# Four-layer transformer with conv-pool mixer, routed experts, biased attention and feed-forward

A Trainium2 kernel in Tile, and a series of changes to it. Each change is traced through the code, then its result is given.

`build` runs two A layers (a convolution and pooling mixer, then routed experts), a final norm, and two B layers (feed-forward, two-branch attention, feed-forward) over 256 tokens whose residual stays in SBUF as `self.x`. Most matmuls use operands split into a high and a low F32R part, and `mm3` sums three of their products in PSUM; ScalarE and VectorE evacuate the results. Modulation rows are accumulated by `ada_piece` on VectorE and broadcast over partitions by a ones matmul in `ada_finish`. Large intermediates share the seven slots of tag `b8`, weight pieces pass through `raw`, `whi` and `wlo`, and PSUM tiles rotate through `acc`, `mm` and `ms`. Tile derives every semaphore and slot release from the accesses, and a runtime `If` in `moe` handles a group that has more than 128 tokens.

## The inputs

The reference program's inputs, by name, type and shape:

~~~text
x: float32 [1, 256, 1024]
c: float32 [1, 1024]
mixer_norm_g: float32 [2, 1024]
w_ada: float32 [2, 1024, 6144]
b_ada: float32 [2, 6144]
w_in: float32 [2, 1024, 3584]
conv_w: float32 [2, 31, 512]
conv_b: float32 [2, 512]
conv_ln_g: float32 [2, 512]
conv_ln_b: float32 [2, 512]
w_conv_out: float32 [2, 512, 1024]
b_conv_out: float32 [2, 1024]
pool_w: float32 [2, 4, 128, 256]
pool_scale: float32 [2, 1024]
w_out: float32 [2, 1024, 1024]
ffn_norm_g: float32 [2, 1024]
w_router_group: float32 [2, 1024, 4]
b_router_group: float32 [2, 4]
w_router_expert: float32 [2, 1024, 32]
b_router_expert: float32 [2, 32]
w_expert_gate: float32 [2, 32, 1024, 256]
w_expert_up: float32 [2, 32, 1024, 256]
w_expert_down: float32 [2, 32, 256, 1024]
final_norm_g: float32 [1024]
c_2: float32 [1, 1024]
rel_bias_2: float32 [32, 16]
ada_w_2: float32 [2, 1024, 9216]
ada_b_2: float32 [2, 9216]
norm_pre_2: float32 [2, 3, 1024]
norm_post_2: float32 [2, 3, 1024]
ffn_w_gate_2: float32 [2, 2, 1024, 2816]
ffn_w_up_2: float32 [2, 2, 1024, 2816]
ffn_w_down_2: float32 [2, 2, 2816, 1024]
mix_w_in_2: float32 [2, 1024, 2304]
mix_b_in_2: float32 [2, 2304]
mix_w_out_2: float32 [2, 1024, 1024]
attn_sinks_2: float32 [2, 8]
group_gain_2: float32 [2, 1024]
~~~

## The kernel

This version passes the check below. Parts that the changes do not touch are left out, as marked.

~~~python
import math
from contextlib import ExitStack
import numpy as np
import concourse.bass as bass
import concourse.tile as tile
from concourse import mybir
F32 = mybir.dt.float32
F32R = mybir.dt.float32r
I32 = mybir.dt.int32
AF = mybir.ActivationFunctionType
ALU = mybir.AluOpType
PSUM = bass.MemoryType.PSUM
DRAM = bass.MemoryType.DRAM
P = 128
D = 1024
S = 256
EPS = 1e-6
DFF = 2816
NH = DFF // P
KC = 31
NEG = -1e30
def piece_index():
    idx, n = {}, 0
    def add(*key):
        nonlocal n
        idx[key] = n
        n += 1
# ... lines 28 to 55 left out
IDX, NPIECE = piece_index()
SWA_PERM = np.concatenate([np.r_[j * 64:(j + 1) * 64, (4 + j) * 64:(5 + j) * 64] for j in range(4)])
def kt_view(w):
    k, n = w.shape
    return w.reshape(k // P, P, n).transpose(1, 0, 2)
def col_view(v):
    return v.reshape(-1, P).T
COLS_A = dict(convw=(0, 4 * KC), convb=(124, 4), lng=(128, 4), lnb=(132, 4), bco=(136, 8), psc=(144, 8), br=(152, 1))
NCA = 153
COLS_B = dict(bq=(0, 4), bk=(4, 1), bv=(5, 1), bqb=(6, 4), bkb=(10, 4), gain=(14, 8))
NCB = 22
def t5_bucket_np(n):
    n = np.maximum(n, 0)
    nf = np.maximum(n, 1).astype(np.float32)
    large = 16 + (np.log(nf / np.float32(16)) / np.float32(math.log(8.0)) * np.float32(16)).astype(np.int32)
    return np.where(n < 16, n, np.minimum(large, 31))
def consts():
    cc = np.zeros((P, 128 * 2 + 512 + 4 + 8 + 4), np.float32)
    cc[:, 0:128] = np.eye(P)
    cc[:, 128:256] = np.arange(P)[:, None] < np.arange(P)[None, :]
    cc[:, 256:768] = np.arange(512)[None]
    cc[:, 768:772] = 4 - np.arange(4)[None]
    cc[:, 772:780] = 8 - np.arange(8)[None]
    cc[:, 780:784] = np.arange(P)[:, None] + 128 * np.arange(4)[None]
    rc = np.zeros((1, 4 * S), np.float32)
    for g in range(4):
        rc[0, g * S:(g + 1) * S] = 1.0 / np.minimum(np.arange(1, S + 1), 2 << g)
    i = np.arange(384)
    dist = 255 - i
    e = (t5_bucket_np(dist)[None] == np.arange(32)[:, None]).astype(np.float32)
    mk = np.zeros((1, 768), np.float32)
    mk[0, :384] = np.where((dist >= 0) & (dist < 128), 0.0, NEG)
    mk[0, 384:] = np.where(dist >= 0, 0.0, NEG)
    return cc, rc, e, mk
def layout(a):
    a = {k: np.asarray(v) for k, v in a.items()}
    w = np.empty((NPIECE, P, 2048), np.float32)
    def put(src, *key):
        w[IDX[key]] = src.reshape(P, 2048)
    for l in range(2):
        for nm, arr, nv in (("adaA", a["w_ada"][l], 6), ("adaB", a["ada_w_2"][l], 9)):
            kt = kt_view(arr)
# ... lines 98 to 134 left out
    cb = np.zeros((2, P, NCB), np.float32)
    def put_col(dst, table, name, val):
        o, n = table[name]
        dst[:, o:o + n] = val
# ... lines 139 to 153 left out
    wr = np.stack([np.concatenate([kt_view(a["w_router_group"][l]), kt_view(a["w_router_expert"][l])], axis=2)
                   .reshape(P, 8 * 36) for l in range(2)])
    cc, rc, e, mk = consts()
    f = np.ascontiguousarray
    return dict(
# ... lines 159 to 164 left out
        bvb=f(a["mix_b_in_2"][:, 1792:]), sinks=f(a["attn_sinks_2"][:, [0, 4, 1, 5, 2, 6, 3, 7]]),
        rel=f(a["rel_bias_2"][:, [0, 4, 1, 5, 2, 6, 3, 7] + list(range(8, 16))]),
        cc=cc, rc=rc, e=e, mk=mk,
    )
class Program:
    def __init__(self, ctx, tc, aps):
        self.ctx, self.tc, self.nc, self.aps = ctx, tc, tc.nc, aps
        p = lambda name, bufs, **k: ctx.enter_context(tc.tile_pool(name=name, bufs=bufs, **k))
        self.cpool = p("const", 1)
        self.raw = p("raw", 5)
        self.hl = p("hl", 3)
        self.b8 = p("b8", 7)
        self.rows = p("rows", 4)
        self.sm = p("sm", 2)
        self.acc = p("acc", 4, space=PSUM)
        self.mm = p("mm", 3, space=PSUM)
        self.ms = p("ms", 1, space=PSUM)
        self.dram = p("dram", 1, space=DRAM)
        self.setup()
    def big(self, shape, dt=F32, name="big"):
        return self.b8.tile(shape, dt, tag="b8", name=name)
    def parts(self, *shapes, dt=F32, name="parts"):
        t = self.b8.tile([P, 2176], dt, tag="b8", name=name)
        out, o = [], 0
        for s in shapes:
            n = int(np.prod(s))
            v = t[:, o:o + n]
            out.append(v.rearrange("p (a b) -> p a b", a=s[0]) if len(s) == 2 else v)
            o += n
        assert o <= 2176
        return out
    def t2(self, shape, name, dt=F32):
        return self.sm.tile(shape, dt, tag="t2", name=name, bufs=4)
    def t1(self, shape, name, dt=F32):
        return self.sm.tile(shape, dt, tag="t1", name=name, bufs=4)
    def ahl(self, shape):
        return [self.sm.tile(shape, F32R, tag=n, name=n, bufs=2) for n in ("ahi", "alo")]
    def pacc(self, shape, name="pacc"):
        return self.acc.tile(shape, F32, tag="acc", name=name)
    def pmm(self, shape, name="pmm"):
        return self.mm.tile(shape, F32, tag="mm", name=name)
    def pms(self, shape, name="pms"):
        return self.ms.tile(shape, F32, tag="ms", name=name)
    def small(self, shape, tag, dt=F32, bufs=None):
        return self.sm.tile(shape, dt, tag=tag, name=tag, **({"bufs": bufs} if bufs else {}))
    def bcast(self, row, n, dst):
        self.nc.gpsimd.dma_start(dst, bass.AP(tensor=row.tensor, offset=row.offset, ap=[[0, P], [1, n]]))
    def setup(self):
        nc, c = self.nc, self.cpool
        cc = c.tile([P, 784], F32, name="cc")
        nc.sync.dma_start(cc, self.aps["cc"])
        self.ident = cc[:, 0:128]
        self.tri = cc[:, 128:256]
        self.iota = cc[:, 256:768]
        self.w4 = cc[:, 768:772]
        self.w8 = cc[:, 772:780]
        self.icol = cc[:, 780:784]
        self.x = []
        for t in range(2):
            xt = c.tile([P, D], F32, name=f"x{t}")
            nc.sync.dma_start(xt, self.aps["x"][t * P:(t + 1) * P])
            self.x.append(xt)
        self.ones = c.tile([P, P], F32, name="ones")
        nc.vector.memset(self.ones, 1.0)
        self.ones_r = c.tile([P, P], F32R, name="ones_r")
        nc.scalar.copy(self.ones_r, self.ones)
        self.o512 = c.tile([P, P], F32, name="o512")
        nc.vector.memset(self.o512, 1.0 / 512)
        self.mhalf = c.tile([P, 1], F32, name="mhalf")
        nc.vector.memset(self.mhalf, -0.5)
        self.eps = c.tile([P, 1], F32, name="eps")
        nc.vector.memset(self.eps, EPS)
        cv = c.tile([P, 16], F32, name="cv")
        nc.sync.dma_start(cv, self.aps["cvec"])
        self.cact = c.tile([P, 16], F32, name="cact")
        nc.scalar.activation(self.cact, cv, AF.Silu)
    def piece(self, *key):
        t = self.raw.tile([P, 2048], F32, tag="raw", name="raw")
        self.nc.sync.dma_start(t, self.aps["w"][IDX[key]])
        return t
    def split_piece(self, raw, n=2048):
        hi = self.hl.tile([P, 2048], F32R, tag="whi", name="whi")
        lo = self.hl.tile([P, 2048], F32R, tag="wlo", name="wlo")
        self.nc.scalar.copy(hi[:, :n], raw[:, :n])
        self.nc.vector.tensor_tensor(lo[:, :n], raw[:, :n], hi[:, :n].bitcast(F32), ALU.subtract)
        return hi, lo
    def weights(self, *key, k):
        hi, lo = self.split_piece(self.piece(*key))
        v = lambda t: t.rearrange("p (k n) -> p k n", k=k)
        return v(hi), v(lo)
    def mm3(self, out, a, b, start, stop):
        nc = self.nc
        nc.tensor.matmul(out, a[0], b[0], start=start, stop=False)
        nc.tensor.matmul(out, a[1], b[0], start=False, stop=False)
        nc.tensor.matmul(out, a[0], b[1], start=False, stop=stop)
    def ada_piece(self, blk, l, m, j):
        nc = self.nc
        if j == 0:
            acc = self.rows.tile([P, D], F32, tag="adaacc", name="adaacc", bufs=2)
            nc.gpsimd.memset(acc, 0.0)
            src = self.aps["ba"][l * 6 + m] if blk == "A" else self.aps["bb"][l * 9 + m]
            nc.gpsimd.dma_start(acc[0:1], bass.AP(tensor=src.tensor, offset=src.offset, ap=[[D, 1], [1, D]]))
            self.ada_acc[blk, l, m] = acc
        acc = self.ada_acc[blk, l, m]
        raw = self.piece("ada" + blk, l, m, j)
        o = 0 if blk == "A" else 8
        for t in range(2):
            k = o + 2 * j + t
            nc.vector.scalar_tensor_tensor(acc, raw[:, t * D:(t + 1) * D], self.cact[:, k:k + 1], acc,
                                           op0=ALU.mult, op1=ALU.add)
    def ada_finish(self, blk, l, m):
        nc = self.nc
        acc = self.ada_acc.pop((blk, l, m))
        out = self.rows.tile([P, D], F32, tag="mod", name=f"mod{m}", bufs=4)
        kind = m % 3
        g = None
        if blk == "A":
            if kind == 1:
                g = self.aps["mng" if m == 1 else "fng"][l]
        elif kind:
            g = self.aps["npre" if kind == 1 else "npost"][l * 3 + m // 3]
        if g is not None:
            self.bcast(g, D, out)
        for h in range(2):
            s = slice(h * 512, (h + 1) * 512)
            hi = self.rows.tile([P, 512], F32R, tag="adahi", name="adahi", bufs=1)
            lo = self.rows.tile([P, 512], F32R, tag="adalo", name="adalo", bufs=1)
            nc.scalar.copy(hi, acc[:, s])
            nc.vector.tensor_tensor(lo, acc[:, s], hi.bitcast(F32), ALU.subtract)
            ps = self.pms([P, 512], "adaps")
            nc.tensor.matmul(ps, self.ones_r, hi, start=True, stop=False)
            nc.tensor.matmul(ps, self.ones_r, lo, start=False, stop=True)
            if g is None:
                nc.scalar.copy(out[:, s], ps)
            elif kind == 1:
                nc.vector.scalar_tensor_tensor(out[:, s], ps, 1.0, out[:, s], op0=ALU.add, op1=ALU.mult)
            else:
                nc.vector.scalar_tensor_tensor(out[:, s], ps, 1.0 if m == 5 else 0.5, out[:, s], op0=ALU.mult,
                                               op1=ALU.mult)
        self.mod[blk, l, m] = out
    ada_acc, mod = {}, {}
    def ada(self, blk, l, m):
        for j in range(4):
            self.ada_piece(blk, l, m, j)
        self.ada_finish(blk, l, m)
    def ada_steps(self, blk, l, ms):
        for m in ms:
            for j in range(4):
                self.ada_piece(blk, l, m, j)
                if j == 3:
                    self.ada_finish(blk, l, m)
                yield
    def rstd(self, ss, n, scale, tag="rs"):
        nc = self.nc
        ms = self.small([P, n], tag + "m")
        nc.vector.tensor_scalar(ms, ss, scale, EPS, op0=ALU.mult, op1=ALU.add)
        r = self.small([P, n], tag)
        nc.gpsimd.tensor_tensor(r, ms, self.mhalf[:, 0:1].to_broadcast([P, n]), ALU.pow)
        return r
    def rstd_map(self, var):
        nc = self.nc
        vs = self.t1([P, S], "vs")
        nc.scalar.activation(vs, var, AF.Sqrt, bias=self.eps)
        rs = self.t1([P, S], "lnrs")
        nc.vector.reciprocal(rs, vs)
        return rs
    def norm_row(self, t, h, G, sh):
        nc, x = self.nc, self.x[t]
        ss = self.small([P, 1], "ss")
        nc.scalar.activation(h, x, AF.Square, accum_out=ss)
        r = self.rstd(ss, 1, 1.0 / D)
        if sh is None:
            nc.vector.scalar_tensor_tensor(h, x, r, G, op0=ALU.mult, op1=ALU.mult)
            return
        nc.vector.scalar_tensor_tensor(h, x, r, G, op0=ALU.mult, op1=ALU.mult)
        nc.vector.tensor_tensor(h, h, sh, ALU.add)
    def transposed_split(self, t, h, hi, lo):
        nc = self.nc
        for q in range(2):
            ps = self.pmm([P, 4, P], "trp")
            for j in range(4):
                k = 4 * q + j
                nc.tensor.transpose(ps[:, j], h[:, k * P:(k + 1) * P], self.ident)
            d = (slice(None), slice(4 * q, 4 * q + 4), slice(t * P, (t + 1) * P))
            nc.scalar.copy(hi[d], ps)
            nc.vector.tensor_tensor(lo[d], ps, hi[d].bitcast(F32), ALU.subtract)
    def norm_T(self, G, sh):
        h = self.big([P, 2, D], name="hnat")
        hi = self.big([P, 8, S], F32R, name="hThi")
        lo = self.big([P, 8, S], F32R, name="hTlo")
        for t in range(2):
            self.norm_row(t, h[:, t], G, sh)
            self.transposed_split(t, h[:, t], hi, lo)
        return hi, lo
    def mixer_a(self, l, bg):
        nc = self.nc
        cols = self.cpool.tile([P, NCA], F32, tag="colsA", name="colsA")
# ... lines 362 to 367 left out
        def proj(j):
            w = self.weights("win", l, j, k=8)
            ps = self.pmm([P, 2, S], "projps")
            for f in range(2):
                for k in range(8):
                    self.mm3(ps[:, f], [t[:, k, f * P:(f + 1) * P] for t in w], (hi[:, k], lo[:, k]),
                             k == 0, k == 7)
            return ps
# ... lines 376 to 397 left out
        for t in (u, sa, sb):
            nc.gpsimd.memset(t[:, :, 0:16], 0.0)
        for j in range(2):
            ps = proj(4 + j)
            nc.scalar.copy(u[:, 2 * j:2 * j + 2, 16:], ps)
            next(bg, None)
        rc = self.rows.tile([P, 4, S], F32, tag="mod", name="rc", bufs=4)
        self.bcast(self.aps["rc"], 4 * S, rc.rearrange("p a b -> p (a b)"))
        nc.vector.tensor_tensor(sa[:, :, 16:], u[:, :, 16:], u[:, :, 15:271], ALU.add)
        nc.vector.tensor_tensor(sb[:, 1:, 16:], sa[:, 1:, 16:], sa[:, 1:, 14:270], ALU.add)
# ... lines 408 to 412 left out
        for j in range(4):
            ps = proj(10 + j)
            nc.scalar.activation(gate[1][:, 2 * j:2 * j + 2], ps, AF.Sigmoid)
            next(bg, None)
        phi, plo = self.parts((4, S), (4, S), dt=F32R, name="poolhl")
        nc.scalar.copy(phi, pd)
        nc.vector.tensor_tensor(plo, pd, phi.bitcast(F32), ALU.subtract)
        mean = self.pms([P, S], "mean")
        for c in range(4):
            nc.tensor.matmul(mean, self.o512, cacc[:, c], start=c == 0, stop=c == 3)
        for c in range(4):
            nc.vector.tensor_tensor(cacc[:, c], cacc[:, c], mean, ALU.subtract)
        var = self.pms([P, S], "var")
        for c in range(4):
            sq = self.t1([P, S], "lnsq")
            nc.scalar.activation(sq, cacc[:, c], AF.Square)
            nc.tensor.matmul(var, self.o512, sq, start=c == 0, stop=c == 3)
        rs = self.rstd_map(var)
        nc.vector.tensor_tensor(cacc, cacc, rs[:, None, :].to_broadcast([P, 4, S]), ALU.mult)
        chi, clo = self.parts((4, S), (4, S), dt=F32R, name="convhl")
        for c in range(4):
            nc.scalar.activation(cacc[:, c], cacc[:, c], AF.Silu, bias=col("lnb", c), scale=col("lng", c))
        nc.scalar.copy(chi, cacc)
        nc.vector.tensor_tensor(clo, cacc, chi.bitcast(F32), ALU.subtract)
        pwr = self.raw.tile([P, 2048], F32, tag="raw", name="raw")
        nc.sync.dma_start(pwr[:, :1024], self.aps["pw"][l])
        pw = [t[:, :1024].rearrange("p (k n) -> p k n", k=4) for t in self.split_piece(pwr, 1024)]
        mhi = self.big([P, 8, S], F32R, name="mhi")
        mlo = self.big([P, 8, S], F32R, name="mlo")
        for j in range(4):
            if j % 2 == 0:
# ... lines 444 to 446 left out
            for f in range(2):
                fo = (2 * (j % 2) + f) * P
                for k in range(4):
                    self.mm3(pa[:, f], [t[:, k, fo:fo + P] for t in wc], (chi[:, k], clo[:, k]), k == 0, k == 3)
                self.mm3(pb[:, f], [t[:, j, f * P:(f + 1) * P] for t in pw], (phi[:, j], plo[:, j]), True, True)
            m1 = self.t2([P, 2, S], "m1")
            m2 = self.t2([P, 2, S], "m2")
            for f in range(2):
                ft = 2 * j + f
# ... lines 456 to 459 left out
            nc.vector.tensor_tensor(m1, m1, m2, ALU.add)
            d = slice(2 * j, 2 * j + 2)
            nc.scalar.copy(mhi[:, d], m1)
            nc.vector.tensor_tensor(mlo[:, d], m1, mhi[:, d].bitcast(F32), ALU.subtract)
        self.out_proj("wout", l, mhi, mlo, lambda ps, t: self.add_gated(ps, t, self.mod["A", l, 2]))
# ... lines 465 to 477 left out
    def add_gated(self, ps, t, g):
        nc = self.nc
        for h in range(2):
            s = slice(h * 512, (h + 1) * 512)
            tmp = self.t2([P, 512], "tmp")
            nc.vector.tensor_tensor(tmp, ps[h], g[:, s], ALU.mult)
            nc.vector.tensor_tensor(self.x[t][:, s], self.x[t][:, s], tmp, ALU.add)
    def moe(self, l, bg):
# ... lines 486 to 491 left out
        hd = self.dram.tile([S, D], F32, name=f"hd{l}")
        wr = self.cpool.tile([P, 8, 36], F32, tag="wr", name="wr")
        nc.gpsimd.dma_start(wr.rearrange("p a b -> p (a b)"), self.aps["wr"][l])
        br = self.cpool.tile([P, 1], F32, tag="br", name="br")
# ... lines 496 to 518 left out
        def sm(n, tag):
            used[0] += n
            return scratch[:, :, used[0] - n:used[0]]
# ... lines 522 to 525 left out
        def onehot(val, n, wts, tag):
            m = sm(1, tag + "m")
            nc.vector.tensor_reduce(m, val, axis=mx, op=ALU.max)
            eq = sm(n, tag + "e")
            nc.vector.tensor_tensor(eq, val, bc(m, n), ALU.is_ge)
            nc.vector.tensor_tensor(eq, eq, wts[:, None, :].to_broadcast([P, 2, n]), ALU.mult)
            s = sm(1, tag + "s")
            nc.vector.tensor_reduce(s, eq, axis=mx, op=ALU.max)
            oh = sm(n, tag + "o")
            nc.vector.tensor_tensor(oh, eq, bc(s, n), ALU.is_equal)
            return oh, m
        def softexp(val, m, n, tag):
            d = sm(n, tag + "d")
            nc.vector.tensor_tensor(d, val, bc(m, n), ALU.subtract)
            ex = sm(n, tag + "x")
            nc.scalar.activation(ex, d, AF.Exp)
            return ex
# ... lines 543 to 595 left out
        slot2 = self.cpool.tile([P, 2, 1], F32, tag="slot2", name="slot2")
        nc.vector.tensor_scalar(slot2, pos, -128.0, None, op0=ALU.add)
        cb2 = self.cpool.tile([P, 2, 8], F32, tag="cb2", name="cb2")
# ... lines 599 to 606 left out
        ovi = self.cpool.tile([P, 2], I32, tag="ovi", name="ovi")
        nc.vector.tensor_copy(ovi, ovf)
        Pm, PT = self.parts((2, 512), (4, S), dt=F32R, name="perm")
        for t in range(2):
            nc.vector.tensor_scalar(Pm[:, t], self.iota, slot[:, t], None, op0=ALU.is_equal)
        sp = self.pms([P, S], "slotps")
        for t in range(2):
            nc.tensor.matmul(sp[:, t * P:(t + 1) * P], slot[:, t].to_broadcast([P, P]), self.ident, start=True,
                             stop=True)
        for g in range(4):
            nc.vector.tensor_scalar(PT[:, g], sp, self.icol[:, g:g + 1], None, op0=ALU.is_equal)
        cw = self.gather_cw(Pm, cb, 4)
        xg = self.gather(Pm, hhi, hlo, 512)
        for g in range(4):
            self.expert_group(g * 128, xg, cw[:, g], PT[:, g], g2,
                              lambda e, j: self.piece("exp", l, g * 8 + e, j), bg)
        flag = nc.values_load(ovi[0:1, 0:1], min_val=0, max_val=1,
                              skip_runtime_bounds_check_because="a sum of at most one comparison")
        with self.tc.If(flag > 0):
            grp = nc.values_load(ovi[0:1, 1:2], engines=(mybir.EngineType.SP,), min_val=0, max_val=3,
                                 skip_runtime_bounds_check_because="the place of one of four groups")
            base = IDX["exp", l, 0, 0]
            ha = self.big([P, 2, D], name="h2")
            nc.sync.dma_start(ha, hd.rearrange("(t p) d -> p t d", p=P))
            hhi = self.big([P, 2, D], F32R, name="h2hi")
            hlo = self.big([P, 2, D], F32R, name="h2lo")
            nc.scalar.copy(hhi, ha)
            nc.vector.tensor_tensor(hlo, ha, hhi.bitcast(F32), ALU.subtract)
            Po, PTo = self.parts((2, P), (S,), dt=F32R, name="permo")
            for t in range(2):
                nc.vector.tensor_scalar(Po[:, t], self.iota[:, :P], slot2[:, t], None, op0=ALU.is_equal)
            sp = self.pms([P, S], "slotps")
            for t in range(2):
                nc.tensor.matmul(sp[:, t * P:(t + 1) * P], slot2[:, t].to_broadcast([P, P]), self.ident,
                                 start=True, stop=True)
            nc.vector.tensor_scalar(PTo, sp, self.icol[:, 0:1], None, op0=ALU.is_equal)
            cwo = self.gather_cw(Po, cb2, 1)
            xo = self.gather(Po, hhi, hlo, P)
            def dyn(e, j):
                t = self.raw.tile([P, 2048], F32, tag="raw", name="raw")
                src = self.aps["w"][bass.ds(grp * 24 + (base + e * 3 + j), 1)]
                nc.sync.dma_start(t, src.rearrange("o p n -> p (o n)"))
                return t
            self.expert_group(0, xo, cwo[:, 0], PTo, g2, dyn, iter(()))
    def gather_cw(self, Pm, cb, n):
        nc = self.nc
        ps = self.pms([P, n, 8], "cwps")
        for g in range(n):
            for t in range(2):
                nc.tensor.matmul(ps[:, g], Pm[:, t, g * P:(g + 1) * P].bitcast(F32), cb[:, t], start=t == 0,
                                 stop=t == 1)
        cw = self.small([P, n, 8], f"cw{n}")
        nc.vector.tensor_copy(cw, ps)
        return cw
    def gather(self, Pm, hhi, hlo, n):
        nc = self.nc
        xg = []
        for q in range(2):
            ghi = self.big([P, 4, n], F32R, name="xghi")
            glo = self.big([P, 4, n], F32R, name="xglo")
            for j in range(4):
                k = 4 * q + j
                ps = self.pmm([P, n], "xgps")
                for i, src in enumerate((hhi, hlo)):
                    for t in range(2):
                        nc.tensor.matmul(ps, src[:, t, k * P:(k + 1) * P], Pm[:, t], start=(i, t) == (0, 0),
                                         stop=(i, t) == (1, 1))
                nc.scalar.copy(ghi[:, j], ps)
                nc.vector.tensor_tensor(glo[:, j], ps, ghi[:, j].bitcast(F32), ALU.subtract)
            xg.append((ghi, glo))
        return xg
    def expert_group(self, off, xg, cw, PT, g2, load, bg):
        nc = self.nc
        yp = [self.pacc([P, 512], "yps") for _ in range(2)]
# ... lines 681 to 704 left out
        for hf in range(2):
            s = slice(hf * 512, (hf + 1) * 512)
            yg = self.t2([P, 512], "yg")
            nc.vector.tensor_tensor(yg, yp[hf], g2[:, s], ALU.mult)
            nc.scalar.copy(yhi[:, s], yg)
            nc.vector.tensor_tensor(ylo[:, s], yg, yhi[:, s].bitcast(F32), ALU.subtract)
        for t in range(2):
            for hf in range(2):
                s = slice(hf * 512, (hf + 1) * 512)
                ps = self.pmm([P, 512], "scps")
                lhs = PT[:, t * P:(t + 1) * P]
                nc.tensor.matmul(ps, lhs, yhi[:, s], start=True, stop=False)
                nc.tensor.matmul(ps, lhs, ylo[:, s], start=False, stop=True)
                nc.vector.tensor_tensor(self.x[t][:, s], self.x[t][:, s], ps, ALU.add)
    def final_norm(self):
        G = self.rows.tile([P, D], F32, tag="mod", name="fing", bufs=4)
        self.bcast(self.aps["fin"][0], D, G)
        for t in range(2):
            self.norm_inplace(t, G)
    def norm_inplace(self, t, G):
        nc = self.nc
        x = self.x[t]
        junk = self.rows.tile([P, D], F32, tag="adaacc", name="junk", bufs=2)
        ss = self.small([P, 1], "ss")
        nc.scalar.activation(junk, x, AF.Square, accum_out=ss)
        r = self.rstd(ss, 1, 1.0 / D)
        nc.vector.scalar_tensor_tensor(x, x, r, G, op0=ALU.mult, op1=ALU.mult)
    def setup_b(self):
        nc = self.nc
        rel = self.cpool.tile([32, 16], F32, name="rel")
        nc.gpsimd.dma_start(rel, self.aps["rel"])
        e = self.t2([32, 384], "rele")
        nc.gpsimd.dma_start(e, self.aps["e"])
        mk = self.big([P, 2, 384], name="relm")
        self.bcast(self.aps["mk"], 768, mk.rearrange("p a b -> p (a b)"))
        self.td = self.dram.tile([P, 16, 384], F32, name="td")
        for q in range(4):
            t = self.big([P, 4, 384], name="relt")
            for j in range(4):
                hd = 4 * q + j
                ps = self.pms([P, 384], "relps")
                nc.tensor.matmul(ps, rel[:, hd:hd + 1].to_broadcast([32, P]), e, start=True, stop=True)
                nc.vector.tensor_tensor(t[:, j], ps, mk[:, hd // 8], ALU.add)
            nc.gpsimd.dma_start(self.td[:, 4 * q:4 * q + 4], t)
    def bias_tile(self, i):
        b = self.big([P, 8, S], name=f"bias{i}")
        ta = self.td[:, 8 * i:8 * i + 8]
        self.nc.gpsimd.dma_start(b, bass.AP(tensor=ta.tensor, offset=ta.offset + 127,
                                            ap=[[16 * 384 - 1, P], [384, 8], [1, S]]))
        return b
    def post_norm(self, ps, t, R):
        nc = self.nc
        ss = self.small([P, 2], "pss")
        junk = self.t2([P, 512], "pjunk")
        for h in range(2):
            nc.scalar.activation(junk, ps[h], AF.Square, accum_out=ss[:, h:h + 1])
        s1 = self.small([P, 1], "pss1")
        nc.vector.tensor_tensor(s1, ss[:, 0:1], ss[:, 1:2], ALU.add)
        r = self.rstd(s1, 1, 1.0 / D, "prs")
        for h in range(2):
            s = slice(h * 512, (h + 1) * 512)
            tmp = self.t2([P, 512], "tmp")
            nc.vector.scalar_tensor_tensor(tmp, ps[h], r, R[:, s], op0=ALU.mult, op1=ALU.mult)
            nc.vector.tensor_tensor(self.x[t][:, s], self.x[t][:, s], tmp, ALU.add)
    def ffn(self, l, f, bg):
        nc = self.nc
        m0 = 6 * f
        hi, lo = self.norm_T(self.mod["B", l, m0 + 1], self.mod["B", l, m0])
        yp = [[self.pacc([P, 512], "ffps") for _ in range(2)] for _ in range(2)]
        acts = []
        for i in range(NH):
            w = self.weights("gu", l, f, i, k=8)
            ps = self.pmm([P, 2, S], "guT")
            for u in range(2):
                for k in range(8):
                    self.mm3(ps[:, u], [t[:, k, u * P:(u + 1) * P] for t in w], (hi[:, k], lo[:, k]), k == 0, k == 7)
            sg = self.t1([P, S], "fsg")
            nc.scalar.activation(sg, ps[:, 0], AF.Silu)
            act = self.t1([P, S], "fact")
            nc.vector.tensor_tensor(act, ps[:, 1], sg, ALU.mult)
            ahi, alo = self.ahl([P, S])
            nc.scalar.copy(ahi, act)
            nc.vector.tensor_tensor(alo, act, ahi.bitcast(F32), ALU.subtract)
            acts.append((ahi, alo))
            if i % 2:
                wd = self.weights("dn", l, f, i // 2, k=2)
                for ii in (i - 1, i):
                    for t in range(2):
                        for h in range(2):
                            self.mm3(yp[t][h], [a[:, t * P:(t + 1) * P] for a in acts[ii]],
                                     [x[:, ii % 2, h * 512:(h + 1) * 512] for x in wd], ii == 0, ii == NH - 1)
            next(bg, None)
        for t in range(2):
            self.post_norm(yp[t], t, self.mod["B", l, m0 + 2])
    def mixer_b(self, l, bg):
        nc = self.nc
        cols = self.cpool.tile([P, NCB], F32, tag="colsB", name="colsB")
        nc.gpsimd.dma_start(cols, self.aps["cb"][l])
        col = lambda nm, j=0: cols[:, COLS_B[nm][0] + j:COLS_B[nm][0] + j + 1]
        bvb = self.t2([P, 512], "bvb")
        self.bcast(self.aps["bvb"][l], 512, bvb)
        sk = self.cpool.tile([P, 8], F32, tag="sk", name="sk")
        self.bcast(self.aps["sinks"][l], 8, sk)
        hi, lo = self.norm_T(self.mod["B", l, 4], self.mod["B", l, 3])
        def projT(j, outs):
            w = self.weights("mixin", l, j, k=8)
            ps = self.pmm([P, 2, S], "mixps")
            for f in range(2):
                for k in range(8):
                    self.mm3(ps[:, f], [t[:, k, f * P:(f + 1) * P] for t in w], (hi[:, k], lo[:, k]),
                             k == 0, k == 7)
                dst, b, q = outs[f]
                if q:
                    nc.vector.tensor_scalar(dst, ps[:, f], b, 0.125, op0=ALU.add, op1=ALU.mult)
                else:
                    nc.scalar.activation(dst, ps[:, f], AF.Identity, bias=b)
            next(bg, None)
        qa, kv, va = self.parts((4, S), (2, S), (2, P), name="qkva")
        yT = self.big([P, 8, S], name="yT")
        projT(2, [(kv[:, 0], col("bk"), 0), (kv[:, 1], col("bv"), 0)])
        vt = self.pms([P, 2, P], "vatr")
        for t in range(2):
            nc.tensor.transpose(vt[:, t], kv[:, 1, t * P:(t + 1) * P], self.ident)
        nc.scalar.copy(va, vt)
        bias = self.bias_tile(0)
        for j in range(2):
            projT(j, [(qa[:, 2 * j + f], col("bq", 2 * j + f), 1) for f in range(2)])
        for j in range(4):
            self.attend(j, qa[:, j], kv[:, 0], lambda t, s: va[:, t, s * 64:(s + 1) * 64], sk[:, 2 * j:2 * j + 2],
                        bias[:, 2 * j:2 * j + 2], yT[:, j])
        kb, qb = self.parts((4, S), (4, S), name="qkb")
        vb = self.big([P, 2, 512], name="vb")
        bias = self.bias_tile(1)
        for j in range(2):
            projT(5 + j, [(kb[:, 2 * j + f], col("bkb", 2 * j + f), 0) for f in range(2)])
            projT(3 + j, [(qb[:, 2 * j + f], col("bqb", 2 * j + f), 1) for f in range(2)])
        for j in range(2):
            w = self.weights("mixin", l, 7 + j, k=8)
            ps = self.pmm([P, 2, S], "vbps")
            for t in range(2):
                for k in range(8):
                    self.mm3(ps[:, t], [m[:, k, t * P:(t + 1) * P] for m in (hi, lo)], [x[:, k] for x in w], k == 0,
                             k == 7)
                s = slice(j * 256, (j + 1) * 256)
                nc.vector.tensor_tensor(vb[:, t, s], ps[:, t], bvb[:, s], ALU.add)
            next(bg, None)
        for j in range(4):
            self.attend(j, qb[:, j], kb[:, j], lambda t, s: vb[:, t, (2 * j + s) * 64:(2 * j + s + 1) * 64], None,
                        bias[:, 2 * j:2 * j + 2], yT[:, 4 + j])
        yhi = self.big([P, 8, S], F32R, name="ybhi")
        ylo = self.big([P, 8, S], F32R, name="yblo")
        for g in range(2):
            sq = self.big([P, 4, S], name="gsq")
            nc.scalar.activation(sq, yT[:, 4 * g:4 * g + 4], AF.Square)
            ss = self.pms([P, S], "gss")
            for c in range(4):
                nc.tensor.matmul(ss, self.o512, sq[:, c], start=c == 0, stop=c == 3)
            rs = self.rstd_map(ss)
            for c in range(4):
                k = 4 * g + c
                nc.vector.scalar_tensor_tensor(yT[:, k], yT[:, k], col("gain", k), rs, op0=ALU.mult, op1=ALU.mult)
                nc.scalar.copy(yhi[:, k], yT[:, k])
                nc.vector.tensor_tensor(ylo[:, k], yT[:, k], yhi[:, k].bitcast(F32), ALU.subtract)
        self.out_proj("mixout", l, yhi, ylo, lambda ps, t: self.post_norm(ps, t, self.mod["B", l, 5]))
    def attend(self, j, qT, kT, v, sk, bias, out):
        nc = self.nc
        op = self.pms([P, S], "ops")
        for s in range(2):
            r = slice(s * 64, (s + 1) * 64)
            ps = self.pmm([P, 384], "scoreps")
            nc.tensor.matmul(ps[:, 0:128], qT[r, 0:128], kT[r, 0:128], start=True, stop=True)
            nc.tensor.matmul(ps[:, 128:384], qT[r, 128:256], kT[r, 0:256], start=True, stop=True)
            sc = self.t2([P, 384], "sc")
            m = self.small([P, 2], "am")
            init = -3e38 if sk is None else sk[:, s:s + 1]
            nc.vector.tensor_tensor_reduce(sc[:, 0:128], ps[:, 0:128], bias[:, s, 128:256], 1.0, init, ALU.add,
                                           ALU.max, m[:, 0:1])
# ... lines 882 to 885 left out
            den = self.small([P, 2], "aden")
            pr = self.t2([P, 384], "pr")
            nc.scalar.activation(pr[:, 0:128], sc[:, 0:128], AF.Exp, bias=nm[:, 0:1], accum_out=den[:, 0:1])
            nc.scalar.activation(pr[:, 128:384], sc[:, 128:384], AF.Exp, bias=nm[:, 1:2], accum_out=den[:, 1:2])
            if sk is not None:
                es = self.small([P, 2], "aes")
                nc.scalar.activation(es, nm, AF.Exp, bias=sk[:, s:s + 1])
# ... lines 893 to 895 left out
            nc.vector.tensor_scalar(pr[:, 0:128], pr[:, 0:128], ri[:, 0:1], None, op0=ALU.mult)
            nc.vector.tensor_scalar(pr[:, 128:384], pr[:, 128:384], ri[:, 1:2], None, op0=ALU.mult)
            tp = self.pmm([P, 384], "ptr")
            for i in range(3):
                nc.tensor.transpose(tp[:, i * P:(i + 1) * P], pr[:, i * P:(i + 1) * P], self.ident)
            pT = self.t2([P, 384], "pT")
            nc.scalar.copy(pT, tp)
            nc.tensor.matmul(op[r, 0:256], v(0, s), pT[:, 0:256], start=True, stop=False)
            nc.tensor.matmul(op[r, 128:256], v(1, s), pT[:, 256:384], start=False, stop=True)
        nc.scalar.copy(out, op)
def build(ctx, tc, aps, stages=("A0", "A1", "FN", "B0", "B1")):
    k = Program(ctx, tc, aps)
    k.ada_acc, k.mod = {}, {}
    for st in stages:
        if st == "FN":
            k.final_norm()
            continue
        if st[0] == "B" and not hasattr(k, "td"):
            k.setup_b()
        l = int(st[1])
        none = iter(())
        if st[0] == "A":
            if st[2:] in ("", "m"):
                for m in (0, 1, 2):
                    k.ada("A", l, m)
                k.mixer_a(l, none)
            if st[2:] in ("", "e"):
                for m in (3, 4, 5):
                    k.ada("A", l, m)
                k.moe(l, none)
        else:
            for i, part in enumerate("fmg"):
                if st[2:] in ("", part):
                    for m in (0, 1, 2):
                        k.ada("B", l, 3 * i + m)
                    if part == "m":
                        k.mixer_b(l, none)
                    else:
                        k.ffn(l, i // 2, none)
    for t in range(2):
        k.nc.sync.dma_start(aps["out"][t * P:(t + 1) * P], k.x[t])
def kernel(**inputs):
    import concourse.bacc as _bacc
    from concourse.bass_utils import run_bass_kernel_spmd as _run
    arrays = layout(inputs)
    nc = _bacc.Bacc("TRN2", target_bir_lowering=False, num_devices=1)
    aps = {n: nc.dram_tensor(n, a.shape, mybir.dt.from_np(a.dtype), kind="ExternalInput").ap()
           for n, a in arrays.items()}
    aps["out"] = nc.dram_tensor("out", (S, D), F32, kind="ExternalOutput").ap()
    with tile.TileContext(nc) as tc:
        with ExitStack() as ctx:
            build(ctx, tc, aps)
    r = _run(nc, [arrays], core_ids=[0])
    return r.results[0]["out"].reshape(1, S, D)
~~~

## The check

Each version is built for the chip and then run in the instruction-level simulator with its race detector on. The run must end, and the outputs must be finite and agree with the reference within bounds. A version can fail by a data race (a PSUM bank conflict among them), a semaphore race, a deadlock, NaN or inf, wrong values, a read of memory that it has not written, or a refusal by the build. The simulator fills memory that was never written with NaN and refuses most reads of bytes that still belong to an earlier tile. Tile gives a tile its slot at its first write; tiles of one tag take their slots in the order in which the code first writes them, while other ready work may be reordered; a deadlock over slots is found when the kernel is built.

## Change 1, to the kernel above

~~~diff
--- before.py
+++ after.py
@@ -83,9 +83,9 @@
     i = np.arange(384)
     dist = 255 - i
     e = (t5_bucket_np(dist)[None] == np.arange(32)[:, None]).astype(np.float32)
-    mk = np.zeros((1, 768), np.float32)
-    mk[0, :384] = np.where((dist >= 0) & (dist < 128), 0.0, NEG)
-    mk[0, 384:] = np.where(dist >= 0, 0.0, NEG)
+    mk = np.zeros((16, 384), np.float32)
+    mk[:8] = np.where((dist >= 0) & (dist < 128), 0.0, NEG)
+    mk[8:] = np.where(dist >= 0, 0.0, NEG)
     return cc, rc, e, mk
 def layout(a):
     a = {k: np.asarray(v) for k, v in a.items()}
@@ -180,6 +180,7 @@
         self.mm = p("mm", 3, space=PSUM)
         self.ms = p("ms", 1, space=PSUM)
         self.dram = p("dram", 1, space=DRAM)
+        self.ada_acc, self.mod = {}, {}
         self.setup()
     def big(self, shape, dt=F32, name="big"):
         return self.b8.tile(shape, dt, tag="b8", name=name)
@@ -302,7 +303,6 @@
                 nc.vector.scalar_tensor_tensor(out[:, s], ps, 1.0 if m == 5 else 0.5, out[:, s], op0=ALU.mult,
                                                op1=ALU.mult)
         self.mod[blk, l, m] = out
-    ada_acc, mod = {}, {}
     def ada(self, blk, l, m):
         for j in range(4):
             self.ada_piece(blk, l, m, j)
@@ -735,22 +735,17 @@
         nc.gpsimd.dma_start(rel, self.aps["rel"])
         e = self.t2([32, 384], "rele")
         nc.gpsimd.dma_start(e, self.aps["e"])
-        mk = self.big([P, 2, 384], name="relm")
-        self.bcast(self.aps["mk"], 768, mk.rearrange("p a b -> p (a b)"))
-        self.td = self.dram.tile([P, 16, 384], F32, name="td")
-        for q in range(4):
-            t = self.big([P, 4, 384], name="relt")
-            for j in range(4):
-                hd = 4 * q + j
-                ps = self.pms([P, 384], "relps")
-                nc.tensor.matmul(ps, rel[:, hd:hd + 1].to_broadcast([32, P]), e, start=True, stop=True)
-                nc.vector.tensor_tensor(t[:, j], ps, mk[:, hd // 8], ALU.add)
-            nc.gpsimd.dma_start(self.td[:, 4 * q:4 * q + 4], t)
+        mk = self.t2([16, 384], "relm")
+        nc.gpsimd.dma_start(mk, self.aps["mk"])
+        ps = self.pms([16, 384], "relps")
+        nc.tensor.matmul(ps, rel, e, start=True, stop=True)
+        nc.vector.tensor_tensor(mk, ps, mk, ALU.add)
+        self.td = self.dram.tile([16, 384], F32, name="td")
+        nc.gpsimd.dma_start(self.td, mk)
     def bias_tile(self, i):
         b = self.big([P, 8, S], name=f"bias{i}")
-        ta = self.td[:, 8 * i:8 * i + 8]
-        self.nc.gpsimd.dma_start(b, bass.AP(tensor=ta.tensor, offset=ta.offset + 127,
-                                            ap=[[16 * 384 - 1, P], [384, 8], [1, S]]))
+        ta = self.td[8 * i:8 * i + 8]
+        self.nc.gpsimd.dma_start(b, bass.AP(tensor=ta.tensor, offset=ta.offset, ap=[[1, P], [384, 8], [1, S]]))
         return b
     def post_norm(self, ps, t, R):
         nc = self.nc
@@ -815,7 +810,9 @@
                              k == 0, k == 7)
                 dst, b, q = outs[f]
                 if q:
-                    nc.vector.tensor_scalar(dst, ps[:, f], b, 0.125, op0=ALU.add, op1=ALU.mult)
+                    for t in range(2):
+                        s = slice(t * P, (t + 1) * P)
+                        nc.vector.tensor_scalar(dst[:, s], ps[:, f, s][:, ::-1], b, 0.125, op0=ALU.add, op1=ALU.mult)
                 else:
                     nc.scalar.activation(dst, ps[:, f], AF.Identity, bias=b)
             next(bg, None)
@@ -902,36 +899,33 @@
             nc.scalar.copy(pT, tp)
             nc.tensor.matmul(op[r, 0:256], v(0, s), pT[:, 0:256], start=True, stop=False)
             nc.tensor.matmul(op[r, 128:256], v(1, s), pT[:, 256:384], start=False, stop=True)
-        nc.scalar.copy(out, op)
-def build(ctx, tc, aps, stages=("A0", "A1", "FN", "B0", "B1")):
+        for i in range(2):
+            nc.scalar.copy(out[:, i * P:(i + 1) * P], op[:, i * P:(i + 1) * P][:, ::-1])
+PHASES = [("A", 0, "m", (0, 1, 2)), ("A", 0, "e", (3, 4, 5)), ("A", 1, "m", (0, 1, 2)), ("A", 1, "e", (3, 4, 5)),
+          ("F",), ("B", 0, "f", (0, 1, 2)), ("B", 0, "m", (3, 4, 5)), ("B", 0, "g", (6, 7, 8)),
+          ("B", 1, "f", (0, 1, 2)), ("B", 1, "m", (3, 4, 5)), ("B", 1, "g", (6, 7, 8))]
+def build(ctx, tc, aps, phases=range(len(PHASES))):
     k = Program(ctx, tc, aps)
-    k.ada_acc, k.mod = {}, {}
-    for st in stages:
-        if st == "FN":
+    phases = [PHASES[i] for i in phases]
+    mods = [p for p in phases if p[0] != "F"]
+    if any(p[0] == "B" for p in phases):
+        k.setup_b()
+    for m in mods[0][3] if mods else ():
+        k.ada(*mods[0][:2], m)
+    for p in phases:
+        if p[0] == "F":
             k.final_norm()
             continue
-        if st[0] == "B" and not hasattr(k, "td"):
-            k.setup_b()
-        l = int(st[1])
-        none = iter(())
-        if st[0] == "A":
-            if st[2:] in ("", "m"):
-                for m in (0, 1, 2):
-                    k.ada("A", l, m)
-                k.mixer_a(l, none)
-            if st[2:] in ("", "e"):
-                for m in (3, 4, 5):
-                    k.ada("A", l, m)
-                k.moe(l, none)
+        i = mods.index(p)
+        bg = k.ada_steps(*mods[i + 1][:2], mods[i + 1][3]) if i + 1 < len(mods) else iter(())
+        if p[0] == "A":
+            (k.mixer_a if p[2] == "m" else k.moe)(p[1], bg)
+        elif p[2] == "m":
+            k.mixer_b(p[1], bg)
         else:
-            for i, part in enumerate("fmg"):
-                if st[2:] in ("", part):
-                    for m in (0, 1, 2):
-                        k.ada("B", l, 3 * i + m)
-                    if part == "m":
-                        k.mixer_b(l, none)
-                    else:
-                        k.ffn(l, i // 2, none)
+            k.ffn(p[1], "fg".index(p[2]), bg)
+        for _ in bg:
+            pass
     for t in range(2):
         k.nc.sync.dma_start(aps["out"][t * P:(t + 1) * P], k.x[t])
 def kernel(**inputs):
~~~

The change shrinks td to one row per head, reverses queries within each half, and, after the first, runs each modulated phase's ada work as ada_steps inside the modulated phase before. Two things are to be checked: whether bias_tile, the projT query writes and attend's output copy agree on one query order, and whether the four mod slots and two adaacc slots suffice for the interleaved order of first writes.

Row h, column i of `td` holds the bias for distance 255 - i. `bias_tile` steps one column per partition and per key, so entry (p, key) is column p + key, at most 382, with distance 128 + (127 - p) - key; columns `128:256` give (127 - p) - key. `projT` reads each half of `ps` through `[:, ::-1]`, so column p of each half of `qa` and `qb` is that half's query 127 - p, and score row p matches its bias row. Keys, written with flag 0, stay in order. `pT` and `op` inherit the reversed columns, and the copy that reads `op` backwards half by half returns query c to column c.

A phase takes 12 steps of `ada_steps`, with one `adaacc` tile open at a time against two slots. `ffn` and `mixer_b` first call `next(bg)` after `norm_T` has read shift and scale, so one row for `post_norm` and three new rows fill the four `mod` slots. In `moe`, where `bg` goes to `expert_group` after `hhi` and `hlo` are made, `g2` and three new rows do the same. `mixer_a` adds `rc`, a fifth `mod` tile beside the row for `add_gated`, but `rc` serves the pooling that ends in `pd`, which waits on no new row, so its slot comes back. At `final_norm`, three rows for `ffn` and `fing` make four. `for _ in bg` finishes leftover steps before the next phase reads its rows.

Verdict: it passes the check.

Result: the version passed the check.

## Change 2, to the kernel above

~~~diff
--- before.py
+++ after.py
@@ -427,7 +427,10 @@
             sq = self.t1([P, S], "lnsq")
             nc.scalar.activation(sq, cacc[:, c], AF.Square)
             nc.tensor.matmul(var, self.o512, sq, start=c == 0, stop=c == 3)
-        rs = self.rstd_map(var)
+        vs = self.t1([P, S], "vs")
+        nc.vector.tensor_scalar(vs, var, 1.0, EPS, op0=ALU.mult, op1=ALU.add)
+        rs = self.t1([P, S], "lnrs")
+        nc.gpsimd.tensor_tensor(rs, vs, self.mhalf[:, 0:1].to_broadcast([P, S]), ALU.pow)
         nc.vector.tensor_tensor(cacc, cacc, rs[:, None, :].to_broadcast([P, 4, S]), ALU.mult)
         chi, clo = self.parts((4, S), (4, S), dt=F32R, name="convhl")
         for c in range(4):
~~~

The change replaces mixer_a's rstd_map call with a VectorE scale-and-add of EPS into vs and a GpSimd pow by mhalf into lnrs. Two things are to be checked: whether each new instruction's operands lie in memory its engine can access, var being in PSUM, and whether vs and lnrs get t1 slots beside the lnsq tiles and rs lives until cacc is scaled.

`var` comes from `self.pms`, so it lies in PSUM, and its only new reader is `nc.vector.tensor_scalar`. The PSUM page of the Trainium skill lets VectorE read PSUM and gives GpSimd no access to it. The pow on GpSimd reads `vs`, a `t1` tile, and `mhalf`, memset to -0.5 in `setup`, and writes `lnrs`; all three are in SBUF. The result is (var + 1e-6) to the power -0.5, the value `rstd_map` forms as the reciprocal of a square root.

Tag `t1` has four slots, and the loop over `c` fills them with four `lnsq` tiles, each read only by its own `var` matmul. The `tensor_scalar` that first writes `vs` needs the sum closed by `stop=c == 3`, so all four of those reads precede it and slots are free for `vs` and `lnrs`. `vs` is read by the pow alone. `rs` is read by the one multiply that scales `cacc`, and its slot is released only after that read; no other `t1` tile is requested between.

Verdict: it passes the check.

Result: the version passed the check.

## Change 3, to the kernel above

~~~diff
--- before.py
+++ after.py
@@ -859,7 +859,10 @@
             ss = self.pms([P, S], "gss")
             for c in range(4):
                 nc.tensor.matmul(ss, self.o512, sq[:, c], start=c == 0, stop=c == 3)
-            rs = self.rstd_map(ss)
+            vs = self.t1([P, S], "vs")
+            nc.vector.tensor_scalar(vs, ss, 1.0, EPS, op0=ALU.mult, op1=ALU.add)
+            rs = self.t1([P, S], "lnrs")
+            nc.gpsimd.tensor_tensor(rs, vs, self.mhalf[:, 0:1].to_broadcast([P, S]), ALU.pow)
             for c in range(4):
                 k = 4 * g + c
                 nc.vector.scalar_tensor_tensor(yT[:, k], yT[:, k], col("gain", k), rs, op0=ALU.mult, op1=ALU.mult)
~~~

The change replaces mixer_b's rstd_map call with a VectorE add of EPS to ss, written to vs, and a GpSimd pow by mhalf into lnrs. Two things are to be checked: whether the GpSimd pow has only SBUF operands and yields the same reciprocal root as rstd_map, and whether the t1 slots of vs and lnrs rotate safely across both passes over g.

`ss` is a `self.pms` tile in PSUM, and `nc.vector.tensor_scalar` is the instruction that reads it, which the PSUM page of the Trainium skill allows for VectorE. The pow takes `vs` and `mhalf` and writes `lnrs`: two `sm` tiles and one `cpool` tile, all SBUF, so GpSimd meets no PSUM operand. `mhalf` is -0.5, and the pow gives (ss + 1e-6) to the power -0.5. `rstd_map` takes `Sqrt` with bias `eps`, also 1e-6, and then the reciprocal, the same quantity.

Each pass over `g` first writes one `vs` and one `lnrs`, four tiles in all for the four `t1` slots. Earlier holders are `fsg` and `fact` of `ffn`, whose reads stand before `mixer_b` in the code. In a pass, `vs` is read by the pow and `lnrs` by the four `scalar_tensor_tensor` instructions; none of these reads in pass 0 waits on pass 1. The single `ms` slot of `ss` is released by the `tensor_scalar` of pass 0, after which the matmuls of pass 1 may write.

Verdict: it passes the check.

Result: the version passed the check.

## Change 4, to the kernel above

~~~diff
--- before.py
+++ after.py
@@ -815,7 +815,9 @@
                              k == 0, k == 7)
                 dst, b, q = outs[f]
                 if q:
-                    nc.vector.tensor_scalar(dst, ps[:, f], b, 0.125, op0=ALU.add, op1=ALU.mult)
+                    for t in range(2):
+                        s = slice(t * P, (t + 1) * P)
+                        nc.vector.tensor_scalar(dst[:, s], ps[:, f, s][:, ::-1], b, 0.125, op0=ALU.add, op1=ALU.mult)
                 else:
                     nc.scalar.activation(dst, ps[:, f], AF.Identity, bias=b)
             next(bg, None)
~~~

The change makes projT write each 128-column half of a scaled query projection in reversed column order, by two VectorE instructions that read ps backwards. Two things are to be checked: whether the bias_tile rows that attend adds follow the query order now in qa and qb, and whether the columns attend copies to out land in yT at the token positions that out_proj expects.

`bias_tile` starts at `ta.offset + 127` and steps `16 * 384 - 1` per partition, so entry (p, key) is column 127 - p + key of `td`, whose distance is 255 minus that column: 128 + p - key. Row p is thus query 128 + p, and through columns `128:256` query p of the first half. `attend` forms score row p from column p of `qT`, where `projT` has now put query 127 - p. In the first half, row 127 holds query 0 yet passes keys 0 to 127 through its mask, while row 0 holds query 127 and sees key 0 alone. Both `qa` and `qb` are affected. Every row keeps an admitted key, so the softmax stays finite and is simply wrong.

`nc.scalar.copy(out, op)` keeps the column order, so within each half column c of `yT` carries query 127 - c, while `post_norm` adds into `self.x[t]`, whose rows are tokens in natural order. No c equals 127 - c, so this second fault moves every token. The bias add precedes it, and both corrupt the output.

Verdict: it gives wrong values.

Result: the version gave wrong values.

~~~text
output 0 (1, 256, 1024): relative error 1.819e-01 (under 2e-2 is asked for); farthest at (0, 25, 711): 2.171895980834961 for 0.16198666393756866
~~~

## Change 5, to the kernel above

~~~diff
--- before.py
+++ after.py
@@ -632,13 +632,14 @@
             hlo = self.big([P, 2, D], F32R, name="h2lo")
             nc.scalar.copy(hhi, ha)
             nc.vector.tensor_tensor(hlo, ha, hhi.bitcast(F32), ALU.subtract)
-            Po, PTo = self.parts((2, P), (S,), dt=F32R, name="permo")
+            Po = self.big([P, 2, P], F32R, name="Po")
             for t in range(2):
                 nc.vector.tensor_scalar(Po[:, t], self.iota[:, :P], slot2[:, t], None, op0=ALU.is_equal)
             sp = self.pms([P, S], "slotps")
             for t in range(2):
                 nc.tensor.matmul(sp[:, t * P:(t + 1) * P], slot2[:, t].to_broadcast([P, P]), self.ident,
                                  start=True, stop=True)
+            PTo = self.big([P, S], F32R, name="PTo")
             nc.vector.tensor_scalar(PTo, sp, self.icol[:, 0:1], None, op0=ALU.is_equal)
             cwo = self.gather_cw(Po, cb2, 1)
             xo = self.gather(Po, hhi, hlo, P)
~~~

The change replaces the shared parts tile of Po and PTo in moe's overflow branch with two b8 tiles, PTo being requested after the slotps matmuls. Two things are to be checked: whether seven b8 slots hold every tile live at once until gather's last matmul has read hhi and hlo, and whether Po and PTo keep the shapes and dtype that gather_cw, gather and expert_group index.

Once `hlo` is written `h2` is dead, and the `b8` tiles of the branch up to the end of `gather` are `h2hi`, `h2lo`, `Po`, `PTo` and, in `gather`, two pairs of `xghi` and `xglo`: eight tiles for seven slots. `Po` and `PTo` are small, but each takes a whole slot of the tag. `PTo` is first written before the first `xghi`, so the tile left without a slot is the `xglo` of `q` = 1.

`Po`, `h2hi` and `h2lo` are read until the matmuls of `j` = 3, `q` = 1. The first pair, the second `xghi` and `PTo` are handed to `expert_group`, traced after `gather`. Without a slot, `glo[:, 0]` is never written and its `xgps` tile stays; `j` = 1 and 2 take the other two of three `mm` slots. The matmul for `j` = 3 finds no PSUM tile, so `h2hi`, `h2lo` and `Po` are never released.

The shapes hold: `Po` is [128, 2, 128] and `PTo` [128, 256], both F32R as the views were. That does not open the circle, and the branch cannot be scheduled.

Verdict: it deadlocks.

Result: the version deadlocked.

~~~text
DeadlockException: Deadlock detected!
Tile xglo_4155 (needed by I-4162, InstTensorTensor from kernel.py::676) is waiting for a slot of tag 'b8' of pool 'b8' (bufs=7); all of that tag's slots are held by PTo_4117, Po_4111, h2hi_4107, h2lo_4108, xghi_4124, xghi_4154, xglo_4125.
Tile whi_4255 (needed by I-4257, InstTensorCopy from kernel.py::248) is waiting for a slot of tag 'whi' (without tag= or offset=, a tile's tag is its name) of pool 'hl' (bufs=3); all of that tag's slots are held by whi_4189, whi_4207, whi_4236.
Tile xgps_4177 (needed by I-4178, InstMatmult from kernel.py::673) is waiting for a slot of tag 'mm' of pool 'mm' (bufs=3); all of that tag's slots are held by xgps_4156, xgps_4163, xgps_4170.
[cut]
~~~
